# A change to a kernel

A Trainium2 kernel in Tile. Each change is traced through the code before it is run; then its result is given, and at the end why.

## The inputs

From the reference program:

~~~python
D_MODEL = 1024
BATCH = 1
SEQ = 512
DEPTH = 2
CHUNK = 64
D_MIX = D_MODEL
D_ATTN = D_MIX // 2
D_RG = D_MIX // 4
D_S5 = D_MIX - D_ATTN - D_RG
ATTN_HEAD_DIM = 64
ATTN_HEADS = D_ATTN // ATTN_HEAD_DIM
N_PREV_CHUNKS = 8
BAND = (N_PREV_CHUNKS + 1) * CHUNK
REL_CLIP = 128
RG_CONV_WIDTH = 4
RG_BLOCKS = 4
RG_BLOCK_DIM = D_RG // RG_BLOCKS
RG_C = 8.0
S5_GROUP_DIM = 16
S5_GROUPS = D_S5 // S5_GROUP_DIM
S5_STATE = 64
D_IN = 3 * D_ATTN + 2 * D_RG + D_S5
FFN_DIM = 2816
N_EXPERTS = 8
TOP_K = 2
EXPERT_DIM = 2816
EXPERT_BLOCK = 128
N_DENSE = (DEPTH + 1) // 2
N_MOE = DEPTH // 2
EPS = 1e-6
kernel_name = "hybrid_chunk_attn_rglru_s5_moe"
_first_inputs = setup_inputs
_narrow_inputs = setup_inputs
~~~

The reference program's inputs, by name, type and shape:

~~~text
x: float32 [1, 512, 1024]
norm_mix_g: float32 [2, 1024]
w_in: float32 [2, 1024, 2304]
attn_rel_bias: float32 [2, 8, 257]
rg_conv_w: float32 [2, 4, 256]
rg_conv_b: float32 [2, 256]
rg_wx: float32 [2, 4, 64, 64]
rg_bx: float32 [2, 256]
rg_wa: float32 [2, 4, 64, 64]
rg_ba: float32 [2, 256]
rg_lambda: float32 [2, 256]
s5_a_re: float32 [2, 16, 64]
s5_a_im: float32 [2, 16, 64]
s5_log_dt: float32 [2, 16]
s5_b_re: float32 [2, 16, 64, 16]
s5_b_im: float32 [2, 16, 64, 16]
s5_c_re: float32 [2, 16, 16, 64]
s5_c_im: float32 [2, 16, 16, 64]
s5_d: float32 [2, 256]
s5_w_glu: float32 [2, 256, 256]
g_group: float32 [2, 1024]
w_out: float32 [2, 1024, 1024]
norm_ffn_g: float32 [2, 1024]
ffn_w1: float32 [1, 1024, 2816]
ffn_w3: float32 [1, 1024, 2816]
ffn_w2: float32 [1, 2816, 1024]
moe_router: float32 [1, 1024, 8]
moe_w1: float32 [1, 8, 1024, 2816]
moe_w3: float32 [1, 8, 1024, 2816]
moe_w2: float32 [1, 8, 2816, 1024]
final_norm_g: float32 [1024]
~~~

## The kernel

This version passes the check below. Parts that the changes do not touch are left out, as marked.

~~~python
import math
from contextlib import ExitStack
import numpy as np
import concourse.bass as bass
import concourse.tile as tile
from concourse import mybir
from concourse.bass import ds
from concourse._compat import with_exitstack
F32 = mybir.dt.float32
F16 = mybir.dt.float16
I32 = mybir.dt.int32
U32 = mybir.dt.uint32
AF = mybir.ActivationFunctionType
OP = mybir.AluOpType
SP = mybir.EngineType.SP
S = 512
D = 1024
NB = S // 128
KD = D // 128
H = 8
FF = 2816
NF = FF // 128
NE = 8
NG = 16
WS = 1024.0
AS = 16.0
GS = 4.0
QS = 0.25
VS = 16.0
PS = 1024.0
OS = VS * PS
OUT_S = 1.0 / (WS * AS)
EPS = 1e-6
PAIRS = [(0, 7), (1, 6), (2, 5), (3, 4)]
VARS = [[(248, 64), (288, 56), (330, 72)],
# ... lines 36 to 38 left out
NV = 3
NP_ = len(PAIRS)
TOP = [max(n[i] for n in VARS[p]) for i in range(2) for p in range(NP_)]
CAPS = TOP[:4] + TOP[:3:-1]
LOW = [min(n[i] for n in VARS[p]) for i in range(2) for p in range(NP_)]
KEPT = [q for q in range(NE) if q % NP_ < NP_ - 1]
BASE = [sum(TOP[i] for i in KEPT if i < q) for q in range(NE)]
OVB = sum(TOP[q] for q in KEPT)
NI = 336
# ... lines 48 to 61 left out
AHEAD = 4
HI_AHEAD = 6
RAW_BUFS = 8
GEN_BUFS = 5
FETCH0 = 4
WH_BUFS = 8
WL_BUFS = 6
T4_BUFS = 24
T2_BUFS = 12
MAXOV = _max_overflow_blocks()
ZROW = OVB + 128 * MAXOV
ROWS = ZROW + 128
ORDER = [(
# ... lines 75 to 87 left out
UNIT = {"pu.": 4, "px.": 6, "pg.": 8, "q.": 10, "k.": 11}
# ... lines 89 to 91 left out
def tile_trunk(ctx: ExitStack, tc: tile.TileContext, a: dict, out: bass.AP, dbg=None, upto=99):
    nc = tc.nc
    dbg = dbg or {}
    V, A, P, T, SY = nc.vector, nc.scalar, nc.gpsimd, nc.tensor, nc.sync
    cpool = ctx.enter_context(tc.tile_pool(name="cpool", bufs=1))
    smp = ctx.enter_context(tc.tile_pool(name="smp", bufs=4))
    early = ctx.enter_context(ExitStack())
    t4p = early.enter_context(tc.tile_pool(name="t4p", bufs=T4_BUFS))
    t2p = early.enter_context(tc.tile_pool(name="t2p", bufs=T2_BUFS))
    psp = ctx.enter_context(tc.tile_pool(name="psp", bufs=8, space=bass.MemoryType.PSUM))
    drp = ctx.enter_context(tc.tile_pool(name="drp", bufs=1, space=bass.MemoryType.DRAM))
    ctx.enter_context(tc.manual_schedule())
    def t4(shape, dt=F32, name="t"):
        return t4p.tile(shape, dt, tag="t4", name=name)
    def t2(shape, dt=F32, name="s"):
        return t2p.tile(shape, dt, tag="t2", name=name)
    def bank(shape=None, name="ps"):
        return psp.tile(shape or [128, 512], F32, tag="b", name=name)
    def sm(cols, dt=F32, name="sm", bufs=4, tag=None):
        return smp.tile([128, cols], dt, tag=tag or f"sm{name}{cols}", name=name, bufs=bufs)
    def dump(name, ap):
        if name in dbg:
            P.dma_start(dbg[name], ap)
    xt = [cpool.tile([128, D], F32, name=f"x{b}") for b in range(NB)]
    cst = cpool.tile([128, a["cst"].shape[1]], F32, name="cst")
# ... lines 117 to 123 left out
    s5p = cpool.tile([128, 3, 16], F32, name="s5p")
    rgp = cpool.tile([128, 2, 2, 8], F32, name="rgp")
    gcol = cpool.tile([128, 2, 2, 2], F32, name="gcol")
    pcn = cpool.tile([128, 3, 16], F32, name="pcn")
# ... lines 128 to 130 left out
    def load_gain(key, ap, q=A):
        gb[key] = t4([128, D], name=f"g{key}")
        q.dma_start(gb[key], bass.AP(tensor=ap.tensor, offset=ap.offset, ap=[[0, 128], [1, D]]))
# ... lines 134 to 138 left out
    def late_loads():
        A.dma_start(rgp, a["rgp"])
        A.dma_start(gcol, a["gcol"])
        A.dma_start(cst[:, 128:], a["cst"][:, 128:])
    units = []
    raws = [cpool.tile([128, 1024], F32, name=f"raw{i}") for i in range(RAW_BUFS)]
    whs = [cpool.tile([128, 1024], F16, name=f"wh{i}") for i in range(WH_BUFS)]
    wls = [cpool.tile([128, 1024], F16, name=f"wl{i}") for i in range(WL_BUFS)]
    W = Ctx()
    W.n_dma = W.n_hi = W.n_lo = W.pos = W.base = 0
    def w_add(src, n, to=None):
        for o in range(0, n, 1024):
            units.append((src, o, min(1024, n - o), to))
    def w_pump(most=1 << 30):
        while W.n_dma < min(most, len(units)) and W.n_dma - W.n_lo < RAW_BUFS:
            src, o, n, _ = units[W.n_dma]
            SY.dma_start(w_raw(W.n_dma), src(o, n) if callable(src) else src[:, o:o + n])
            W.n_dma += 1
    def w_raw(u):
        return raws[u % RAW_BUFS][:, :units[u][2]]
    def w_hi():
        u = W.n_hi
        if units[u][3] is None:
            A.activation(whs[u % WH_BUFS][:, :units[u][2]], w_raw(u), AF.Copy, scale=WS)
        W.n_hi += 1
# ... lines 164 to 173 left out
        V.scalar_tensor_tensor(lo, w_raw(u), WS, h, op0=OP.mult, op1=OP.subtract)
        W.n_lo += 1
        w_pump()
    def w_ahead(n, nh=0):
        def ok(u, last):
            return u < min(last, len(units)) and units[u][3] is None and u < W.n_dma
        while ok(W.n_lo, min(W.pos + n, W.base + WL_BUFS)):
            w_lo()
        while ok(W.n_hi, min(W.pos + nh, W.base + WH_BUFS)):
            w_hi()
    def w_take(n=1, ahead=AHEAD, hi=HI_AHEAD):
        W.base = W.pos
        w_ahead(n - 1 + ahead, n - 1 + hi)
        r = range(W.pos, W.pos + n)
        assert W.n_lo >= W.pos + n
        W.pos += n
        return [(whs[u % WH_BUFS], wls[u % WL_BUFS]) for u in r]
    def w_get():
        return w_take()[0]
    def w_to(dst):
        assert W.n_lo == W.pos and units[W.n_lo][3] is not None
        w_lo(dst)
        W.pos += 1
        W.base = W.pos
# ... lines 198 to 214 left out
    w_pump()
    def rsqrt_col(ss, n, inv, tagn):
        v = sm(n, name="rv")
        P.tensor_scalar(v, ss, inv, EPS, op0=OP.mult, op1=OP.add)
        y = sm(n, name=f"rw{tagn}")
        P.tensor_tensor(y, v, pcn[:, 0, 0:n], op=OP.pow)
        return y
    def mul(o, x, y, e=None):
        (e or V).tensor_tensor(o, x, y, op=OP.mult)
    def add(o, x, y, e=None):
        (e or V).tensor_tensor(o, x, y, op=OP.add)
    def sub(o, x, y, e=None):
        (e or V).tensor_tensor(o, x, y, op=OP.subtract)
    tcount = [0]
    def tv(n, dt=F32):
        tcount[0] += 1
        return smp.tile([128, n], dt, tag=f"tv{n}_{dt}", name=f"tv{tcount[0]}", bufs=18)
    RND = 12582912.0
    def fma(o, x, c, y, n):
        t = tv(n)
        P.tensor_scalar(t, x, c, None, op0=OP.mult)
        add(o, t, y, P)
    def horner(x, coef, last, n):
        y = tv(n)
        P.tensor_scalar(y, x, coef[0], coef[1], op0=OP.mult, op1=OP.add)
        for c in coef[2:]:
            mul(y, y, x, P)
            P.tensor_scalar(y, y, c, None, op0=OP.add)
        if last is not None:
            mul(y, y, last, P)
        return y
    def vexp(o, x, n):
        P.tensor_tensor(o, pcn[:, 1, 0:n], x, op=OP.pow)
    def vrcp(o, x, n):
        P.tensor_tensor(o, x, pcn[:, 2, 0:n], op=OP.pow)
    def vround(k):
        P.tensor_scalar(k, k, RND, None, op0=OP.add)
        P.tensor_scalar(k, k, RND, None, op0=OP.subtract)
# ... lines 253 to 293 left out
    NP = 16
    are, aim, ldt = s5p[:, 0], s5p[:, 1], s5p[:, 2]
    pc = cpool.tile([128, 16, NP], F32, name="pc")
    dt_, ex, sn, cs, a_re, a_im, f_re, f_im, r8, c8, s8 = (pc[:, i] for i in range(11))
    sp4 = cpool.tile([128, 2, 2, 2], F32, name="sp4")
    rgh = cpool.tile([128, 2, 2, 2], F32, name="rgh")
    sp_xr, sp_yi = tv(NP), tv(NP)
    def small_params():
        vexp(dt_, ldt, NP)
        mul(sp_xr, are, dt_, P)
        mul(sp_yi, aim, dt_, P)
# ... lines 305 to 341 left out
        P.tensor_scalar(z, lv, 0.0, None, op0=OP.max)
        P.tensor_scalar(ng, lv, 0.0, None, op0=OP.min)
# ... lines 344 to 346 left out
        P.tensor_scalar(d2, z, 2.0, None, op0=OP.add)
# ... lines 348 to 351 left out
        P.tensor_scalar(lv, lv, 0.0, None, op0=OP.max)
# ... lines 353 to 357 left out
    def cmul(o_re, o_im, x_re, x_im, y_re, y_im, tmp, e):
        t1, t2 = tmp
        mul(t1, x_re, y_re, e)
        mul(t2, x_im, y_im, e)
        sub(o_re, t1, t2, e)
        mul(t1, x_re, y_im, e)
        mul(t2, x_im, y_re, e)
        add(o_im, t1, t2, e)
    def s5_prep(l):
        Z = Ctx()
# ... lines 368 to 393 left out
        def a1(e=V):
            Z.wb = [t4([128, 8, 8, 16], name=f"wb{i}") for i in range(2)]
            tm = [t4([128, 8, 8, 16], name=f"wbt{i}") for i in range(2)]
            cmul(Z.wb[0], Z.wb[1], big(Z.bb[:, 0]), big(Z.bb[:, 1]), pwb(0, 0), pwb(1, 0), tm, e)
        def a2(e=P):
            Z.ca = [t4([128, 8, 8, 16], name=f"ca{i}") for i in range(2)]
            t1, t2_ = [t4([128, 8, 8, 16], name=f"cat{i}") for i in range(2)]
            cr, ci = Z.bc[:, :, 2], Z.nci
            mul(t1, big(cr), pwb(0, 1), e)
            mul(t2_, big(ci), pwb(1, 1), e)
            add(Z.ca[0], t1, t2_, e)
            mul(t1, big(ci), pwb(0, 1), e)
            mul(t2_, big(cr), pwb(1, 1), e)
            sub(Z.ca[1], t1, t2_, e)
        def a3(e=P):
# ... lines 409 to 411 left out
            E = Z.E
# ... lines 413 to 432 left out
        def a4():
            Z.wbT = [t4([128, 8, 128], name=f"wbT{i}") for i in range(2)]
            for i in range(2):
                for h in range(2):
                    ps = bank([128, 4, 128])
                    for q in range(4):
                        T.transpose(ps[:, q], Z.wb[i][:, 4 * h + q].rearrange("p s c -> p (s c)"), ident)
                    A.activation(Z.wbT[i][:, 4 * h:4 * h + 4], ps, AF.Copy)
            Z.wb = None
# ... lines 442 to 460 left out
        def a6():
            Z.wt = [t4([128, 8, 128], name=f"wt{i}") for i in range(2)]
            for i in range(2):
                P.memset(Z.wt[i], 0.0)
        def a7():
            for i in range(2):
                for k in range(8):
                    A.dma_start(Z.wt[i][16 * k:16 * k + 16, :, 16 * (7 - k):128],
                                Z.K[i][:, :, 0:k + 1].rearrange("p g l c -> p g (l c)"))
            Z.K = None
        Z.steps = [a0, a1, a2, a3, a4, a5, a6, a7]
        return Z
    def mm3(ps, wh, wl, xh, xl, start, stop):
        T.matmul(ps, wh, xh, start=start, stop=False)
        T.matmul(ps, wh, xl, start=False, stop=False)
        T.matmul(ps, wl, xh, start=False, stop=stop)
    def mm3t(ps, xh, xl, wh, wl, start, stop):
        T.matmul(ps, xh, wh, start=start, stop=False)
        T.matmul(ps, xh, wl, start=False, stop=False)
        T.matmul(ps, xl, wh, start=False, stop=stop)
    def split_ps(h, lo, ps, scale):
        A.activation(h, ps, AF.Copy, scale=scale)
        V.scalar_tensor_tensor(lo, ps, scale, h, op0=OP.mult, op1=OP.subtract)
    def norm1(b, g):
        ss = sm(1, name="ss")
        u = t4([128, D], name="u")
        A.activation(u, xt[b], AF.Square, accum_out=ss)
        r = rsqrt_col(ss, 1, 1.0 / D, "n")
        V.scalar_tensor_tensor(u, xt[b], r, g, op0=OP.mult, op1=OP.mult)
        return u
    def norm2(b, u, uh, ul):
        for hf in range(2):
            ps = bank([128, 4, 128])
            for q in range(4):
                T.transpose(ps[:, q], u[:, (4 * hf + q) * 128:(4 * hf + q + 1) * 128], ident)
            split_ps(uh[hf][:, :, b * 128:(b + 1) * 128], ul[hf][:, :, b * 128:(b + 1) * 128], ps, AS)
    def alloc_u(name):
        return [t4([128, 4, 512], F16, name=f"{name}{i}") for i in range(2)]
    def mixer(l, Z, side, n1, n2, u0, n3=lambda b: None):
        st = Ctx()
        uh, ul = alloc_u("uh"), alloc_u("ul")
        us_d = drp.tile([256, 8, 64], F32, name=f"usd{l}")
        ys_d = drp.tile([256, 8, 64], F32, name=f"ysd{l}")
        def load_small():
            st.rgw = t2([128, 2, 2, 128], name="rgw")
            A.dma_start(st.rgw, a["rgw"][l])
            st.wg = t2([128, 2, 256], name="wg")
            A.dma_start(st.wg, a["wglu"][l])
            st.ga = t2([128, 512], name="ga_")
            g = a["g_group"][l]
            A.dma_start(st.ga, bass.AP(tensor=g.tensor, offset=g.offset, ap=[[0, 128], [1, 512]]))
        def proj_v(b, ws, c0, ps):
            m = slice(b * 128, b * 128 + 128)
            for c, (wh, wl) in enumerate(ws, c0):
                for k in range(KD):
                    w = slice(k * 128, k * 128 + 128)
                    mm3t(ps[:, c * 128:(c + 1) * 128], uh[k // 4][:, k % 4, m], ul[k // 4][:, k % 4, m], wh[:, w], wl[:, w],
                         k == 0, k == KD - 1)
            if c0:
                o = st.v[b // 2][:, b % 2]
                split_ps(o[:, :, 0], o[:, :, 1], ps.rearrange("p (h d) -> p h d", h=H), OUT_S * VS)
        def proj(out=None, scale=OUT_S, rr=None, fn=AF.Copy):
            wh, wl = w_get()
            ps = bank()
            for k in range(KD):
                w = slice(k * 128, k * 128 + 128)
                mm3(ps, wh[:, w], wl[:, w], uh[k // 4][:, k % 4], ul[k // 4][:, k % 4], k == 0, k == KD - 1)
            if out is None:
                return ps
            A.activation(out, rr(ps) if rr else ps, fn, scale=scale)
        def rg_conv(i):
            if i == 0:
                st.xc = t4([128, 2, 512], name="xc")
            w = rgp[:, l, i]
            o = st.xc[:, i]
            x0 = st.xr[:, i]
            V.tensor_scalar(o, x0, w[:, 3:4], w[:, 4:5], op0=OP.mult, op1=OP.add)
            for k in (2, 1, 0):
                d = 3 - k
                V.scalar_tensor_tensor(o[:, d:512], x0[:, 0:512 - d], w[:, k:k + 1], o[:, d:512], op0=OP.mult, op1=OP.add)
            if i:
                st.xr = None
        def rg_gates(gi):
            t = t4([128, 2, 512], name="tg")
            if gi:
                st.ta = t
            else:
                st.tx = t
            for i in range(2):
                ps = bank()
                T.matmul(ps, st.rgw[:, gi, i], st.xc[:, i], start=True, stop=True)
                A.activation(t[:, i], ps, AF.Tanh, scale=0.5, bias=rgh[:, l, i, gi:gi + 1])
        def rg_a():
            st.a = t4([128, 2, 512], name="ga")
            for i in range(2):
                A.activation(st.a[:, i], st.ta[:, i], AF.Exp, scale=sp4[:, l, i, 1:2], bias=sp4[:, l, i, 1:2])
            for i in range(2):
                A.activation(st.ta[:, i], st.ta[:, i], AF.Tanh, scale=sp4[:, l, i, 0:1], bias=sp4[:, l, i, 0:1])
            V.scalar_tensor_tensor(st.tx, st.tx, 1.0, st.xc, op0=OP.add, op1=OP.mult)
            mul(st.xc, st.a, st.a, P)
        def rg_b():
            V.scalar_tensor_tensor(st.ta, st.xc, 1.0, st.ta, op0=OP.add, op1=OP.mult)
            A.activation(st.ta, st.ta, AF.Sqrt)
        def rg_scan():
            V.scalar_tensor_tensor(st.tx, st.tx, 0.5, st.ta, op0=OP.mult, op1=OP.mult)
            for i in range(2):
                V.tensor_tensor_scan(st.xc[:, i], st.a[:, i], st.tx[:, i], 0.0, op0=OP.mult, op1=OP.add)
            mul(st.gate, st.xc, st.gate, P)
            st.tx = st.a = st.ta = st.xc = None
        def fnorm(y, gi, k0, half):
            F = Ctx()
            def f1():
                F.sq = t4([128, 2, 512], name="sq")
                A.activation(F.sq, y(), AF.Square)
            def f2():
                ps = bank([128, 512])
                for b in range(NB):
                    for i in range(2):
                        T.matmul(ps[:, b:b + 1], F.sq[:, i, b * 128:(b + 1) * 128], ones[:, 0:1], start=(i == 0), stop=(i == 1))
                ss = sm(4, name="fss")
                V.tensor_copy(ss, ps[:, 0:4])
                r = rsqrt_col(ss, 4, half * half / 256.0, "f")
                F.r2 = sm(4, name="fr2")
                V.tensor_scalar(F.r2, r, half * AS, None, op0=OP.mult)
            def f3():
                if k0 == 0:
                    st.mh[1] = t4([128, 4, 512], F16, name="mh1")
                    st.ml[1] = t4([128, 4, 512], F16, name="ml1")
                pr = bank([128, 512])
                for b in range(NB):
                    T.matmul(pr[:, b * 128:(b + 1) * 128], F.r2[:, b:b + 1].to_broadcast([128, 128]), ident, start=True, stop=True)
                for i in range(2):
                    V.scalar_tensor_tensor(F.sq[:, i], y()[:, i], gcol[:, l, gi, i:i + 1], pr, op0=OP.mult, op1=OP.mult)
                A.activation(st.mh[1][:, k0:k0 + 2], F.sq, AF.Copy)
                sub(st.ml[1][:, k0:k0 + 2], F.sq, st.mh[1][:, k0:k0 + 2])
            return f1, f2, f3
        def s5_out():
            A.dma_start(us_d.rearrange("(h p) s c -> p h s c", h=2), st.us)
        def s5_in():
            st.U = t4([128, NG, 64], name="U")
            src = us_d.rearrange("(g ch) s c -> s ch g c", ch=16)
            for k in range(8):
                A.dma_start(st.U[16 * k:16 * k + 16], src[7 - k])
        def s5_state():
            hb = []
            for i in range(2):
                ps = bank([128, 8, 64])
                for g in range(NG):
                    r = slice(64 * (g % 2), 64 * (g % 2) + 64)
                    T.matmul(ps[r, g // 2], Z.wbT[i][:, g // 2, r], st.U[:, g], start=True, stop=True)
                hb.append(ps)
# ... lines 612 to 620 left out
        def s5_scan():
            rr = Z.R.rearrange("p j c -> p (j c)")
            tm = st.dm
            for i in range(2):
                V.tensor_tensor_scan(tm[i][:, 1].rearrange("p j c -> p (j c)"), rr,
                                     tm[i][:, 0].rearrange("p j c -> p (j c)"), 0.0, op0=OP.mult, op1=OP.add)
            st.sp = t4([128, 2, 8, 64], name="s5p_")
            P.memset(st.sp[:, :, :, 0:1], 0.0)
            er, ei = Z.E[:, 0, :, 0:63], Z.E[:, 1, :, 0:63]
            sr, si = tm[0][:, 1, :, 0:63], tm[1][:, 1, :, 0:63]
            cmul(st.sp[:, 0, :, 1:64], st.sp[:, 1, :, 1:64], sr, si, er, ei, (tm[0][:, 0, :, 0:63], tm[1][:, 0, :, 0:63]), P)
            st.dm = None
        def s5_y(par):
# ... lines 634 to 636 left out
            if True:
                ps = bank([128, 8, 64])
                r = slice(64 * par, 64 * par + 64)
                for jj in range(8):
                    T.matmul(ps[:, jj], Z.wt[par][:, jj], st.U[:, 2 * jj + par], start=True, stop=False)
# ... lines 642 to 647 left out
        def s5_back1():
            dst = ys_d.rearrange("(g ch) s c -> s ch g c", ch=16)
            for s in range(8):
                A.dma_start(dst[s], st.ys[16 * s:16 * s + 16])
        def s5_back2():
            st.yT = t4([128, 2, 512], name="yT")
            A.dma_start(st.yT, ys_d.rearrange("(h p) s c -> p h (s c)", h=2))
        def s5_glu(i):
            if i == 0:
                st.y2 = t4([128, 2, 512], name="y2")
            if True:
# ... lines 659 to 661 left out
                tg = t2([128, 512], name="tg")
                A.activation(tg, ps, AF.Tanh, scale=0.5)
                yv = st.y2[:, i].rearrange("p (c s) -> p s c", s=8)
                V.scalar_tensor_tensor(yv, tg.rearrange("p (s c) -> p s c", s=8), 1.0,
# ... lines 666 to 669 left out
        def load_bias(hp):
            t = t4([128, 2, 512], name="bias")
            A.dma_start(t, a["bias"][l, hp])
            bias[hp] = t
        def att_s(u):
# ... lines 675 to 680 left out
            for s in range(2):
                r = slice(64 * s, 64 * s + 64)
                ps = bank()
                m = slice(qb * 128, qb * 128 + 128)
                T.matmul(ps[:, :n], st.q[hp][:, s, m], st.kh[hp][:, s, 0:n], start=True, stop=False)
                T.matmul(ps[:, :n], st.q[hp][r, s, m], st.kl[hp // 2][r, hp % 2, 0:n], start=False, stop=True)
                V.tensor_tensor_reduce(sc[:, s, :n], ps[:, :n], bias[hp][:, s, 512 - n:512], 1.0, -3.0e38,
                                       op0=OP.add, op1=OP.max, accum_out=mx[:, s:s + 1])
            if qb == NB - 1:
                del st.q[hp], st.kh[hp]
# ... lines 691 to 693 left out
            for s in range(2):
                A.activation(sc[:, s, :n], sc[:, s, :n], AF.Exp, bias=nm[:, s:s + 1], accum_out=sl[:, s:s + 1])
            AT[u] = (sc, sl)
        def att_t(u):
            hp, qb = divmod(u, 4)
            n = 128 * (qb + 1)
            sc, sl = AT[u]
            pT = (t2 if qb < 2 else t4)([128, 2, 2, 256 if qb < 2 else 512], F16, name="pT")
            for s in range(2):
                ps = bank()
                for kb in range(qb + 1):
                    T.transpose(ps[:, kb * 128:(kb + 1) * 128], sc[:, s, kb * 128:(kb + 1) * 128], ident)
                split_ps(pT[:, s, 0, :n], pT[:, s, 1, :n], ps[:, :n], PS)
            V.reciprocal(sl, sl)
            AT[u] = (pT, sl)
        def att_pv(u):
# ... lines 710 to 714 left out
            for s in range(2):
                for kb in range(qb + 1):
                    m = slice(kb * 128, kb * 128 + 128)
                    v = st.v[kb // 2][:, kb % 2, 2 * hp + s]
                    T.matmul(po[:, s], pT[:, s, 0, m], v, start=(kb == 0), stop=False)
# ... lines 720 to 724 left out
        def att_o1(qb):
            ss = sm(1, name="ss")
            o = t2([128, 512], name="o")
            A.activation(o, osb[qb], AF.Square, accum_out=ss)
            r = rsqrt_col(ss, 1, 1.0 / (512 * OS * OS), "n")
            V.scalar_tensor_tensor(o, osb[qb], r, st.ga, op0=OP.mult, op1=OP.mult)
            osb[qb] = o
        def att_o2(qb):
            if qb == 0:
                st.mh[0] = t4([128, 4, 512], F16, name="mh0")
                st.ml[0] = t4([128, 4, 512], F16, name="ml0")
            ps = bank([128, 4, 128])
            o = osb.pop(qb)
            for q in range(4):
                T.transpose(ps[:, q], o[:, q * 128:(q + 1) * 128], ident)
            split_ps(st.mh[0][:, :, qb * 128:(qb + 1) * 128], st.ml[0][:, :, qb * 128:(qb + 1) * 128], ps, AS / OS)
        wo = []
        def load_wo():
            t = t4([128, 2, D], F16, name="wo")
            w_to((t[:, 0], t[:, 1]))
            wo.append(t)
        wops = {}
        def w_out(b, hf, part=None):
            c = slice(hf * 512, hf * 512 + 512)
            m = slice(b * 128, b * 128 + 128)
            if part != 1:
                wops[b, hf] = bank()
            for k in range(KD) if part is None else range(4 * part, 4 * part + 4):
                i = 1 - k // 4
                mm3t(wops[b, hf], st.mh[i][:, k % 4, m], st.ml[i][:, k % 4, m], wo[k][:, 0, c], wo[k][:, 1, c],
                     k == 0, k == KD - 1)
            if part != 0:
                V.scalar_tensor_tensor(xt[b][:, c], wops.pop((b, hf)), OUT_S, xt[b][:, c], op0=OP.mult, op1=OP.add)
        def run(key):
            for f in side.pop(key, []):
                f()
        st.v = [t4([128, 2, H, 2, 64], F16, name=f"v{i}") for i in range(2)]
        g = gb["mix", l]
        u = u0
        for b in (0, 1):
            if b not in u:
                u[b] = norm1(b, g)
        run("start")
# ... lines 768 to 772 left out
        for b in range(NB):
# ... lines 774 to 776 left out
            proj_v(b, ws, 0, pv[b])
            if b < 2 and b + 2 not in u:
                u[b + 2] = norm1(b + 2, g)
            run(("v", b))
# ... lines 781 to 788 left out
        st.q, st.kh, st.kl = {}, {}, {}
        def pu(i):
            if i == 0:
                st.us = t4([128, 2, 8, 64], name="us")
            proj(st.us[:, i].rearrange("p s c -> p c s"), rr=lambda ps: ps.rearrange("p (c s) -> p c s", s=8))
        def px(i):
            if i == 0:
                st.xr = t4([128, 2, 512], name="xr")
            proj(st.xr[:, i])
        def pg(i):
            if i == 0:
                st.gate = t4([128, 2, 512], name="gate")
            proj(st.gate[:, i], fn=AF.Gelu_apprx_tanh)
        def qk(i, isk):
            ps = proj()
            half = (slice(0, 64), slice(64, 128))
            sc = OUT_S * QS if isk else OUT_S * 0.125 / QS
            if isk:
                h = st.kh[i] = t2([128, 2, 512], F16, name="kh")
                if i % 2 == 0:
                    st.kl[i // 2] = t2([128, 2, 512], F16, name="kl")
                lo = st.kl[i // 2][:, i % 2]
                for s in range(2):
                    A.activation(h[half[s], s], ps[half[s]], AF.Copy, scale=sc)
                for s in range(2):
                    V.scalar_tensor_tensor(lo[half[s]], ps[half[s]], sc, h[half[s], s], op0=OP.mult, op1=OP.subtract)
                for s in range(2):
                    V.tensor_copy(h[half[1 - s], s], h[half[s], s])
            else:
                h = st.q[i] = t2([128, 2, 512], F16, name="q")
                for s in range(2):
                    A.activation(h[half[s], s], ps[half[s]], AF.Copy, scale=sc)
                for s in range(2):
                    V.scalar_tensor_tensor(h[half[1 - s], s], ps[half[s]], sc, h[half[s], s], op0=OP.mult, op1=OP.subtract)
        st.mh, st.ml = [None, None], [None, None]
# ... lines 824 to 827 left out
        def un1(b):
            u[b] = n1(b)
        acts = dict(pu=pu, px=px, pg=pg, so=s5_out, si=s5_in, c=rg_conv, z=rg_gates, ra=rg_a, S=att_s, T=att_t, V=att_pv, q=q, k=k, b=load_bias, rb=rg_b, rs=rg_scan, s1=s5_state, s2=s5_scan, s3=s5_y,
                    s4=s5_back1, s5=s5_back2, g=s5_glu, f1=f1, f2=f2, f3=f3, e1=e1, e2=e2, e3=e3, wo=load_wo, o=att_o1, t=att_o2,
                    W=w_out, n=un1, N=lambda b: n2(b, u.pop(b)), r=n3, x=lambda i: side[i](), wa=lambda: w_ahead(AHEAD, HI_AHEAD))
# ... lines 833 to 837 left out
    def make_norm(key, l, tok=None):
        def n1(b):
            u = norm1(b, gb[key, l])
            if tok is not None:
                t = raws[4 + b].bitcast(F16).rearrange("p (i d) -> p i d", i=2)
                tok.append(t)
                A.activation(t[:, 0], u, AF.Copy, scale=AS)
                V.scalar_tensor_tensor(t[:, 1], u, AS, t[:, 0], op0=OP.mult, op1=OP.subtract)
            return u
        def n2(b, u):
            if b == 0:
                hh["h"], hh["l"] = alloc_u("fh"), alloc_u("fl")
            norm2(b, u, hh["h"], hh["l"])
# ... lines 851 to 858 left out
    for b in range(NB):
        dump(f"xm0_{b}", xt[b])
    if upto < 1:
        return
    y_d = drp.tile([ROWS, D], F32, name="y_d")
# ... lines 864 to 871 left out
    def ffn_dense():
        gh, gl = [], []
        def evac(f, pp):
            if f % 4 == 0:
                gh.append(t4([128, 4, 512], F16, name="gh"))
                gl.append(t4([128, 4, 512], F16, name="gl"))
            sl = t2([128, 512], name="slu")
            A.activation(sl, pp[0], AF.Silu, scale=OUT_S)
            V.scalar_tensor_tensor(sl, pp[1], OUT_S * GS, sl, op0=OP.mult, op1=OP.mult)
            A.activation(gh[-1][:, f % 4], sl, AF.Copy)
            sub(gl[-1][:, f % 4], sl, gh[-1][:, f % 4])
        def half(ps, ws, c):
            wh, wl = ws
            for k in range(KD):
                w = slice(k * 128, k * 128 + 128)
                mm3(ps[:, c], wh[:, w], wl[:, w], hh["h"][k // 4][:, k % 4, c], hh["l"][k // 4][:, k % 4, c], k == 0, k == KD - 1)
        lo, hi, al = slice(0, 256), slice(256, 512), slice(0, 512)
        for f in range(NF):
            pp = [bank(), bank()]
            if f == 0:
                ws = w_take(2)
                for m in range(2):
                    half(pp[m], ws[m], lo)
                n2(2, u.pop(2))
                n2(3, u.pop(3))
                for m in range(2):
                    half(pp[m], ws[m], hi)
            else:
                for m in range(2):
# ... lines 901 to 905 left out
        sc = 1.0 / (GS * WS)
        for dt in range(KD):
            ws = w_take(3)
            cd = slice(dt * 128, dt * 128 + 128)
            for b in range(NB):
                ps = bank([128, 128])
                m = slice(b * 128, b * 128 + 128)
                for f in range(NF):
                    wh, wl = ws[f // 8]
                    c = slice((f % 8) * 128, (f % 8) * 128 + 128)
                    mm3t(ps, gh[f // 4][:, f % 4, m], gl[f // 4][:, f % 4, m], wh[:, c], wl[:, c], f == 0, f == NF - 1)
                V.scalar_tensor_tensor(xt[b][:, cd], ps, sc, xt[b][:, cd], op0=OP.mult, op1=OP.add)
                if dt == KD - 1:
                    u1[b] = norm1(b, gb["mix", 1])
            if dt == 4:
                load_gain(("mix", 1), a["norm_mix_g"][1])
    ffn_dense()
    for b in range(NB):
        dump(f"xf0_{b}", xt[b])
    if upto < 2:
        return
    def ctile(name, shape, dt=F32):
        return cpool.tile([128] + shape, dt, name=name)
    rt = ctile("rt", [KD, NE])
    P.dma_start(rt, a["router"])
    rth = ctile("rth", [2, KD, NE], F16)
    A.activation(rth[:, 0], rt, AF.Copy, scale=WS)
    V.scalar_tensor_tensor(rth[:, 1], rt, WS, rth[:, 0], op0=OP.mult, op1=OP.subtract)
    tri16 = ctile("tri16", [3, 128], F16)
# ... lines 935 to 944 left out
    def route(b):
        ps = bank([128, NE])
        m = slice(b * 128, b * 128 + 128)
        for k in range(KD):
            mm3t(ps, hh["h"][k // 4][:, k % 4, m], hh["l"][k // 4][:, k % 4, m], rth[:, 0, k], rth[:, 1, k], k == 0, k == KD - 1)
        V.max(mx[:, b], ps)
        V.max_index(ix[:, b], mx[:, b], ps)
        V.tensor_copy(ixf[:, b], ix[:, b, 0:2])
        V.tensor_tensor(oh[:, b], i8.unsqueeze(1).to_broadcast([128, 2, NE]), ixf[:, b].unsqueeze(2).to_broadcast([128, 2, NE]), op=OP.is_equal)
        add(m16[:, b], oh[:, b, 0], oh[:, b, 1])
# ... lines 955 to 963 left out
    for b in range(NB):
        dump(f"xm1_{b}", xt[b])
    if upto < 3:
        return
    hh["h"] = hh["l"] = None
    sub(gt[:, 2], mx[:, :, 1], mx[:, :, 0], P)
    A.activation(gt[:, 2], gt[:, 2], AF.Exp, scale=OUT_S)
    P.tensor_scalar(gt[:, 0], gt[:, 2], 1.0, None, op0=OP.add)
    P.tensor_tensor(gt[:, 0], gt[:, 0], pcn[:, 2, 0:NB], op=OP.pow)
# ... lines 973 to 984 left out
    mp = ctx.enter_context(tc.tile_pool(name="mp", bufs=1))
    genp = ctx.enter_context(tc.tile_pool(name="genp", bufs=GEN_BUFS))
    def mtile(name, shape, dt=F32):
        return mp.tile([128] + shape, dt, name=name)
    def gen(shape, dt=F32, name="gen"):
        return genp.tile([128] + shape, dt, tag="gen", name=name)
# ... lines 991 to 995 left out
    def ld13(r, f):
        w_add(lambda o, n: a["mw13"][ds(es[r], 1), f, :, o:o + n].rearrange("a p c -> p (a c)"), 2048)
    def ld2(r, c):
        w_add(lambda o, n: a["mw2"][ds(es[r], 1), c, :, o:o + n].rearrange("a p c -> p (a c)"), FF)
# ... lines 1000 to 1002 left out
    for pair in PAIRS:
        for f in range(NF):
            for r in pair:
                ld13(r, f)
        for c in range(KD):
            for r in pair:
                ld2(r, c)
    w_pump()
    cs, er = mtile("cs", [8]), mtile("er", [8])
    def arrange(dst, src):
        V.tensor_copy(dst[:, 0:4], src[:, 0:4])
        for i in range(4):
            V.tensor_copy(dst[:, 4 + i:5 + i], src[:, 7 - i:8 - i])
    arrange(er, cix)
    eq = mtile("eq", [8, NE])
    V.tensor_tensor(eq, er.unsqueeze(2).to_broadcast([128, 8, NE]), i8.unsqueeze(1).to_broadcast([128, 8, NE]), op=OP.is_equal)
    posm = mtile("posm", [NB, NE])
    V.scalar_tensor_tensor(posm, psr, 1.0, m16, op0=OP.add, op1=OP.mult)
    tp = mtile("tp", [NB, 8, NE])
    posq = mtile("posq", [NB, 8])
    V.tensor_tensor(tp, posm.unsqueeze(2).to_broadcast([128, NB, 8, NE]), eq.unsqueeze(1).to_broadcast([128, NB, 8, NE]), op=OP.mult)
    V.tensor_reduce(posq, tp, axis=mybir.AxisListType.X, op=OP.add)
    xgs = [mtile(f"xg{i}", [16 * max(TOP[p] + TOP[4 + p] for p in range(i, NP_, 2))], F16) for i in range(2)]
    gbuf = mtile("gbuf", [2 * NF * max(TOP[p] + TOP[4 + p] for p in range(NP_))], F16)
    ohb = mtile("ohb", [NB * max(TOP[p] + TOP[4 + p] for p in range(NP_))], F16)
    def carve(buf, off, k, n):
        return buf[:, off:off + k * n].rearrange("p (k n) -> p k n", k=k)
    def place(p, i):
        return TOP[p] if i else 0
    class Expert:
        def __init__(self, N, xg, g):
            self.N, self.xg, self.g = N, xg, g
            self.two = N > 256
            self.nblk = next(k for k in range(1, 9) if N % k == 0 and N // k <= 128)
            self.rows = N // self.nblk
        def banks(self):
            if self.two:
                return [bank()[:, :self.N] for _ in range(2)]
            t = bank([128, 2, 256])
            return [t[:, i, :self.N] for i in range(2)]
        def gather(self, d, oh_, low=V.tensor_copy):
            ps = self.banks()
            for i in range(2):
                for b in range(NB):
                    T.matmul(ps[i], tok[b][:, i, d * 128:(d + 1) * 128], oh_[:, b], start=(b == 0), stop=(b == NB - 1))
            A.activation(self.xg[0][:, d], ps[0], AF.Copy)
            low(self.xg[1][:, d], ps[1])
        def up(self, f, get):
            N = self.N
            ps = self.banks()
            for m in range(2):
                wh, wl = get()
                for k in range(KD):
                    w = slice(k * 128, k * 128 + 128)
                    mm3(ps[m], wh[:, w], wl[:, w], self.xg[0][:, k], self.xg[1][:, k], k == 0, k == KD - 1)
            sg = sgp()
            gh, gl = self.g
            A.activation(sg[:, 0, :N], ps[0], AF.Silu, scale=OUT_S)
            V.scalar_tensor_tensor(sg[:, 1, :N], ps[1], OUT_S * GS, sg[:, 0, :N], op0=OP.mult, op1=OP.mult)
            A.activation(gh[:, f], sg[:, 1, :N], AF.Copy)
            sub(gl[:, f], sg[:, 1, :N], gh[:, f], P)
        def down(self, dt, get):
            N = self.N
            ps = bank()
            for f in range(NF):
                if f % 8 == 0:
                    wh, wl = get()
                c = slice((f % 8) * 128, (f % 8) * 128 + 128)
                gh, gl = self.g
                mm3(ps[:, :N], wh[:, c], wl[:, c], gh[:, f], gl[:, f], f == 0, f == NF - 1)
            self.yt = ytp()
            A.activation(self.yt[:, :N], ps[:, :N], AF.Copy, scale=1.0 / (GS * WS))
        def turn(self):
            ps = bank([128, 4, 128])
            for i in range(self.nblk):
                T.transpose(ps[:self.rows, i], self.yt[:, i * self.rows:(i + 1) * self.rows], ident)
            return ps[:self.rows, :self.nblk]
        def back(self, dt, dst):
            ps = self.turn()
            c = slice((dt % 2) * 128, (dt % 2) * 128 + 128)
            if dt % 2 == 0:
                self.y = gen([self.nblk, 256], name="y")
            V.tensor_copy(self.y[:self.rows, :, c], ps)
            if dt % 2:
                P.dma_start(dst(slice((dt // 2) * 256, (dt // 2) * 256 + 256)).rearrange("(i r) d -> r i d", r=self.rows), self.y[:self.rows])
    def sgp():
        return mp.tile([128, 2, max(TOP)], F32, tag="sg", name="sg", bufs=3)
    def ytp():
        return mp.tile([128, max(TOP)], F32, tag="yt", name="yt", bufs=2)
    def ohv(p, i):
        n = TOP[i * NP_ + p]
        return carve(ohb, NB * place(p, i), NB, n)
    def xgv(p, i, n):
        t = TOP[i * NP_ + p]
        o = 16 * place(p, i)
        return [carve(xgs[p % 2], o + 8 * t * j, 8, t)[:, :, :n] for j in range(2)]
    def onehot(p, i, b):
        q = i * NP_ + p
        V.tensor_scalar(ohv(p, i)[:, b], iota1[:, :TOP[q]], posq[:, b, q:q + 1], None, op0=OP.is_equal)
    def gathers(p, d, low=V.tensor_copy):
        for i in range(2):
            n = TOP[i * NP_ + p]
            Expert(n, xgv(p, i, n), None).gather(d, ohv(p, i), low)
# ... lines 1106 to 1113 left out
    V.tensor_tensor(fit, bq(cs, NV), caps_c, op=OP.is_le)
# ... lines 1115 to 1129 left out
    V.tensor_tensor(te, cbk.unsqueeze(3).to_broadcast([128, 3, 8, NE]), eq.unsqueeze(1).to_broadcast([128, 3, 8, NE]), op=OP.mult)
# ... lines 1131 to 1134 left out
    V.tensor_scalar(nb, ov, 0.0, None, op0=OP.is_gt)
# ... lines 1136 to 1139 left out
    w_ahead(2, 2)
    for d in range(4, KD):
        if d == KD - 1:
            _, ctls = nc.values_load_multi_w_load_instructions(ctl[0:1, 0:5], min_val=0, max_val=max(NV, MAXOV))
        gathers(0, d, A.copy if d < 6 else V.tensor_copy)
# ... lines 1145 to 1150 left out
    slot = mtile("slot", [NB, 2])
# ... lines 1152 to 1155 left out
        V.tensor_scalar(dl, ost, 128.0, float(OVB), op0=OP.mult, op1=OP.add)
        sub(dl, dl, ecap)
        add(so, pos, bq(dl, NB))
        V.tensor_tensor(sl, pos, bq(ecap, NB), op=OP.is_ge)
# ... lines 1160 to 1166 left out
        V.tensor_reduce(slot, ts, axis=mybir.AxisListType.X, op=OP.add)
        V.tensor_copy(sloti, slot)
    def blocks():
        ib = iota[:, 0:MAXOV].unsqueeze(2).to_broadcast([128, MAXOV, NE])
        V.tensor_tensor(ob[:, 0], ib, bq(ost, MAXOV), op=OP.is_ge)
        V.tensor_tensor(ob[:, 1], ib, bq(cum, MAXOV), op=OP.is_lt)
        mul(ob[:, 0], ob[:, 0], ob[:, 1])
        mul(ob[:, 0], ob[:, 0], bq(i8, MAXOV))
        V.tensor_reduce(obf, ob[:, 0], axis=mybir.AxisListType.X, op=OP.add)
        V.tensor_copy(obe, obf)
    ctr = mtile("ctr", [1])
    V.memset(ctr, float(OVB))
    def beyond(it):
# ... lines 1180 to 1182 left out
        rel = mp.tile([128, NB, 2], F32, name="rel")
        V.tensor_scalar(rel, slot, ctr, None, op0=OP.subtract)
        x = Expert(128, [carve(xgs[1], 1024 * i, 8, 128) for i in range(2)], [carve(gbuf, 128 * NF * i, NF, 128) for i in range(2)])
        o2 = gen([2, NB, 128], F16, name="o2")
        for b in range(NB):
            V.tensor_scalar(o2[:, 0, b], iota[:, :128], rel[:, b, 0:1], None, op0=OP.is_equal)
            V.scalar_tensor_tensor(o2[:, 1, b], iota[:, :128], rel[:, b, 1:2], o2[:, 0, b], op0=OP.is_equal, op1=OP.add)
        for d in range(KD):
            x.gather(d, o2[:, 1])
        o2 = None
        jobs = [(a["mw13"], f, o, 1024) for f in range(NF) for o in (0, 1024)]
        jobs += [(a["mw2"], c, o, n) for c in range(KD) for o, n in ((0, 1024), (1024, 1024), (2048, 768))]
        ahead = []
        def get():
            while jobs and len(ahead) < 2:
                src, c, o, n = jobs.pop(0)
                r = gen([1024], name="rawo")
                SY.dma_start(r[:, :n], src[ds(e, 1), c, :, o:o + n].rearrange("a p c -> p (a c)"))
                ahead.append((r, n))
            r, n = ahead.pop(0)
            t = gen([2, 1024], F16, name="hlo")
            A.activation(t[:, 0, :n], r[:, :n], AF.Copy, scale=WS)
            V.scalar_tensor_tensor(t[:, 1, :n], r[:, :n], WS, t[:, 0, :n], op0=OP.mult, op1=OP.subtract)
            return t[:, 0], t[:, 1]
        for f in range(NF):
            x.up(f, get)
        for dt in range(KD):
            x.down(dt, get)
            x.back(dt, lambda c: y_d[ds(it * 128 + OVB, 128), c])
        V.tensor_scalar(ctr, ctr, 128.0, None, op0=OP.add)
# ... lines 1213 to 1215 left out
    def pair_last(p, ex):
        YS = 16.0
        load = gen([D], name="gfin")
        g = a["final_norm_g"]
        A.dma_start(load, bass.AP(tensor=g.tensor, offset=g.offset, ap=[[0, 128], [1, D]]))
        oT = mp.tile([128, 2, 2, S], F16, name="oT", tag="oT")
        ge = mp.tile([128, 2, NB], F32, name="ge", tag="ge")
        ssq = mp.tile([128, 2, NB], F32, name="ssq", tag="ssq")
        def setup():
            for i in range(2):
                o = ohv(p, i)
                for j in range(2):
                    ps = bank()
                    for b in range(NB):
                        T.matmul(ps[:ex[i].rows, b * 128:(b + 1) * 128], o[:, b, j * ex[i].rows:(j + 1) * ex[i].rows],
                                 tri16[:, 2], start=True, stop=True)
                    V.tensor_copy(oT[:ex[i].rows, i, j], ps[:ex[i].rows])
        def gates():
            tg = mp.tile([128, NB, 2, NE], F32, name="tg", tag="tg")
            te = mp.tile([128, NB, NE], F32, name="tge", tag="tge")
            for k in range(2):
                mul(tg[:, :, k], oh[:, :, k], gt[:, k].unsqueeze(2).to_broadcast([128, NB, NE]))
            add(te, tg[:, :, 0], tg[:, :, 1])
            for i in range(2):
                mul(tg[:, :, i], te, eq[:, i * NP_ + p].unsqueeze(1).to_broadcast([128, NB, NE]))
                V.tensor_reduce(ge[:, i], tg[:, :, i], axis=mybir.AxisListType.X, op=OP.add)
            V.tensor_scalar(ge, ge, 1.0 / YS, None, op0=OP.mult)
        yg = {}
        def fetch(b, k):
            yg[b, k] = gen([D], name="yg")
            P.indirect_dma_start(out=yg[b, k], out_offset=None, in_=y_d[:, :],
                                 in_offset=bass.IndirectOffsetOnAxis(ap=sloti[:, b, k:k + 1], axis=0))
        def scale(b, k):
            A.activation(yg[b, k], yg[b, k], AF.Copy, scale=gt[:, k, b:b + 1])
        def merge(b, k):
            add(xt[b], yg.pop((b, k)), xt[b], P)
        st = Ctx()
        def back(i, dt):
            ps = ex[i].turn()
            r = ex[i].rows
            if dt % 2 == 0 and i == 0:
                st.yh = gen([2, 2, 2, 256], F16, name="yh")
            c = slice((dt % 2) * 128, (dt % 2) * 128 + 128)
            A.activation(st.yh[:r, i, 0, :, c], ps, AF.Copy, scale=YS)
            V.scalar_tensor_tensor(st.yh[:r, i, 1, :, c], ps, YS, st.yh[:r, i, 0, :, c], op0=OP.mult, op1=OP.subtract)
        def combine(c0, n, b, yh):
            ps = bank([128, 2, 256])
            m = slice(b * 128, b * 128 + 128)
            c = slice(c0 % 256, c0 % 256 + n)
            for i in range(2):
                r = ex[i].rows
                for t, (h, j) in enumerate(((0, 0), (0, 1), (1, 0), (1, 1))):
                    T.matmul(ps[:, i, :n], oT[:r, i, j, m], yh[:r, i, h, j, c], start=(t == 0), stop=(t == 3))
            c = slice(c0, c0 + n)
            for i in range(2):
                V.scalar_tensor_tensor(xt[b][:, c], ps[:, i, :n], ge[:, i, b:b + 1], xt[b][:, c], op0=OP.mult, op1=OP.add)
        steps = {1: [setup], 2: [gates]}
        keys = [(b, k) for b in range(NB) for k in range(2)]
        dsteps = {}
        for n, key in enumerate(keys):
            dsteps.setdefault(FETCH0 + n, []).append(lambda key=key: fetch(*key))
            dsteps.setdefault(FETCH0 + 2 + n, []).append(lambda key=key: scale(*key))
            dsteps.setdefault(FETCH0 + 2 + n, []).append(lambda key=key: merge(*key))
        for f in range(NF):
            for x in ex:
                x.up(f, w_get)
            for fn in steps.pop(f, []):
                fn()
        last = None
        todo = []
        for dt in range(KD):
            for i, x in enumerate(ex):
                x.down(dt, w_get)
                if last is not None:
                    back(*last)
                    if last[0] and last[1] == KD - 2:
                        todo = [(last[1] * 128, 128, b, st.yh) for b in range(NB)]
                    elif last[0] and last[1] % 2:
                        todo = [(last[1] * 128 - 128, 256, b, st.yh) for b in range(NB)]
                last = (i, dt)
                for _ in range(2 if dt < KD - 1 else 4):
                    if todo:
                        combine(*todo.pop(0))
                for fn in dsteps.pop(2 * dt + i, []):
                    fn()
        back(*last)
        n0 = D - 128
        lo, hi = slice(0, n0), slice(n0, D)
        of = [gen([D], name="of") for b in range(NB)]
        for b in range(NB):
            A.activation(of[b][:, lo], xt[b][:, lo], AF.Square, accum_out=ssq[:, 0, b:b + 1])
            mul(of[b][:, lo], xt[b][:, lo], load[:, lo], P)
        for b in range(NB):
            combine(n0, 128, b, st.yh)
            A.activation(of[b][:, hi], xt[b][:, hi], AF.Square, accum_out=ssq[:, 1, b:b + 1])
            add(ssq[:, 0, b:b + 1], ssq[:, 0, b:b + 1], ssq[:, 1, b:b + 1])
            r = rsqrt_col(ssq[:, 0, b:b + 1], 1, 1.0 / D, "n")
            V.scalar_tensor_tensor(of[b][:, hi], xt[b][:, hi], r, load[:, hi], op0=OP.mult, op1=OP.mult)
            A.activation(of[b][:, lo], of[b][:, lo], AF.Copy, scale=r)
            SY.dma_start(out[b * 128:(b + 1) * 128], of[b])
    def pair(p, v):
        late = {3: slots} if p == 0 else {}
        n = VARS[p][v]
        ex = []
        off = 0
        for i in range(2):
            g = [carve(gbuf, off + NF * n[i] * j, NF, n[i]) for j in range(2)]
            off += 2 * NF * n[i]
            ex.append(Expert(n[i], xgv(p, i, n[i]), g))
        if p == NP_ - 1:
            return pair_last(p, ex)
        for f in range(NF):
            for x in ex:
                x.up(f, w_get)
            if NF - 11 < f < NF - 2:
                onehot(p + 1, *divmod(f - NF + 10, NB))
            if f in late:
                late[f]()
        last = None
        def back(i, dt):
            o, m = BASE[i * NP_ + p], n[i]
            ex[i].back(dt, lambda c: y_d[o:o + m, c])
        for dt in range(KD):
            for i, x in enumerate(ex):
                x.down(dt, w_get)
                if last is not None:
                    back(*last)
                last = (i, dt)
            gathers(p + 1, dt)
        back(*last)
    def choose(p, v):
        if v == len(VARS[p]) - 1:
            pair(p, v)
            return dict(W.__dict__)
        start = dict(W.__dict__)
        with tc.If(ctls[p] < v + 1) as c:
            pair(p, v)
        end = dict(W.__dict__)
        W.__dict__.update(start)
        with c.Else():
            other = choose(p, v + 1)
        assert end == other
        return end
    for p in range(NP_):
        choose(p, 0)
def _skew_index():
    i = np.arange(128)[:, None]
    j = np.arange(512)[None, :]
    return np.clip(i + 384 - j, -128, 128) + 128
def pack(inputs):
# ... lines 1366 to 1374 left out
    def w13(w1, w3):
        n = w1.shape[0]
        t = np.stack([w1.reshape(n, 8, 128, NF, 128), w3.reshape(n, 8, 128, NF, 128)], axis=1)
        return c(t.transpose(0, 4, 3, 1, 2, 5)).reshape(n, NF, 128, 2048)
    def w2(w_):
        n = w_.shape[0]
        return c(w_.reshape(n, NF, 128, 8, 128).transpose(0, 3, 2, 1, 4)).reshape(n, 8, 128, FF)
# ... lines 1382 to 1395 left out
    for i, k in enumerate(("rg_wx", "rg_wa")):
        for b in range(4):
            r = slice(64 * (b % 2), 64 * (b % 2) + 64)
            g[:, r, i, b // 2, r] = f[k][:, b]
    o["rgw"] = g
# ... lines 1401 to 1423 left out
def kernel(**inputs):
    import concourse.bacc as _bacc
    from concourse.bass_utils import run_bass_kernel_spmd as _run
    arrays = pack(inputs)
    nc = _bacc.Bacc("TRN2", target_bir_lowering=False, num_devices=1)
    aps = {k: nc.dram_tensor(k, v.shape, mybir.dt.from_np(v.dtype), kind="ExternalInput").ap() for k, v in arrays.items()}
    out = nc.dram_tensor("out", (S, D), F32, kind="ExternalOutput").ap()
    with tile.TileContext(nc) as tc:
        tile_trunk(tc, aps, out)
    r = _run(nc, [arrays], core_ids=[0])
    return r.results[0]["out"].reshape(1, S, D)
~~~

## The check

Each version is built for the chip and then run in the instruction-level simulator with its race detector on. The run must end, and the outputs must be finite and agree with the reference within bounds. A version can fail by a data race, a semaphore race, a deadlock, NaN or inf, wrong values, a read of memory that it has not written, or a refusal by the build. The simulator fills memory that was never written with NaN and refuses most reads of bytes that still belong to an earlier tile. Tile gives a tile its slot at its first write; tiles of one tag take their slots in the order in which the code first writes them, while other ready work may be reordered; a deadlock over slots is found when the kernel is built. The race detector takes semaphore waits and drains, with what follows from them, as order. Queue order serves between TensorE's matmuls and transposes, except in the row-tile case below; on another engine it does not order a compute instruction's write after an earlier compute instruction's read, whatever the distance. It also counts as data races, when nothing orders them, two engines on one PSUM bank and 32-partition quadrant, reads included; two matmuls from different row tiles of one tiling mode into one bank and quadrant; and two Pool instructions in which different Q7 cores both read or both write the same 16 partitions, the cores being counted from each operand's start partition. A wait on an engine's compute instruction covers its earlier compute instructions. Most reads of SBUF or PSUM bytes last written under another tensor's name are refused, padding included.

## Change 1, to the kernel above

~~~diff
--- before.py
+++ after.py
@@ -1283,6 +1283,8 @@
                 fn()
         last = None
         todo = []
+        n0 = D - 256
+        of = []
         for dt in range(KD):
             for i, x in enumerate(ex):
                 x.down(dt, w_get)
@@ -1298,21 +1300,26 @@
                         combine(*todo.pop(0))
                 for fn in dsteps.pop(2 * dt + i, []):
                     fn()
+                if dt >= KD - 2 and not todo and not of:
+                    of = [xgs[1 - p % 2][:, 2 * D * i:2 * D * (i + 1)].bitcast(F32) for i in range(NB - 1)] + [gen([D], name="of")]
+                    sq = ohb[:, :2 * n0].bitcast(F32)
+                    for b in range(NB):
+                        mul(of[b][:, :n0], xt[b][:, :n0], load[:, :n0], P)
+                    for b in range(NB):
+                        A.activation(sq, xt[b][:, :n0], AF.Square, accum_out=ssq[:, 0, b:b + 1])
         back(*last)
-        n0 = D - 128
-        lo, hi = slice(0, n0), slice(n0, D)
-        of = [gen([D], name="of") for b in range(NB)]
         for b in range(NB):
-            A.activation(of[b][:, lo], xt[b][:, lo], AF.Square, accum_out=ssq[:, 0, b:b + 1])
-            mul(of[b][:, lo], xt[b][:, lo], load[:, lo], P)
-        for b in range(NB):
-            combine(n0, 128, b, st.yh)
-            A.activation(of[b][:, hi], xt[b][:, hi], AF.Square, accum_out=ssq[:, 1, b:b + 1])
-            add(ssq[:, 0, b:b + 1], ssq[:, 0, b:b + 1], ssq[:, 1, b:b + 1])
-            r = rsqrt_col(ssq[:, 0, b:b + 1], 1, 1.0 / D, "n")
-            V.scalar_tensor_tensor(of[b][:, hi], xt[b][:, hi], r, load[:, hi], op0=OP.mult, op1=OP.mult)
-            A.activation(of[b][:, lo], of[b][:, lo], AF.Copy, scale=r)
-            SY.dma_start(out[b * 128:(b + 1) * 128], of[b])
+            combine(D - 128, 128, b, st.yh)
+            A.activation(sq[:, :D - n0], xt[b][:, n0:], AF.Square, accum_out=ssq[:, 1, b:b + 1])
+        for h in range(2):
+            c = slice(2 * h, 2 * h + 2)
+            add(ssq[:, 0, c], ssq[:, 0, c], ssq[:, 1, c])
+            r = rsqrt_col(ssq[:, 0, c], 2, 1.0 / D, "n")
+            for i in range(2):
+                b = 2 * h + i
+                V.scalar_tensor_tensor(of[b][:, n0:], xt[b][:, n0:], r[:, i:i + 1], load[:, n0:], op0=OP.mult, op1=OP.mult)
+                A.activation(of[b][:, :n0], of[b][:, :n0], AF.Copy, scale=r[:, i:i + 1])
+                SY.dma_start(out[b * 128:(b + 1) * 128], of[b])
     def pair(p, v):
         late = {3: slots} if p == 0 else {}
         n = VARS[p][v]
~~~

### Trace

1. The diff, hunk by hunk.
 - Hunk 1: `n0 = D - 256` (768, formerly 896) and `of = []` move ahead of the down loop in `pair_last`.
 - Hunk 2, in the loop: once `dt >= KD - 2 and not todo and not of`, three output tiles become F32 views of `xgs[1 - p % 2]`, the fourth is a `gen` tile, and `sq` is an F32 view of `ohb`. Four Pool multiplies and four ScalarE squares run on columns 0..767.
 - Hunk 2, tail: the four `gen` tiles of the old tail go. Four `combine(D - 128, 128, ...)` calls with squares of columns 768..1023 come first, then two groups of two blocks with `rsqrt_col(..., 2, ...)`, the scaling and the output DMA.

2. When does the new block run, and are columns 0..767 of `xt` final then? By hand:
 - At dt=2, 4 and 6 with i=0, `last` is (1,1), (1,3), (1,5), so `todo` gets 256 columns from 0, 256 and 512.
 - At dt=6, i=0 two of the four entries are popped. The test sees two left and is false.
 - At dt=6, i=1, `back(0,6)` runs, the last two are popped, and `todo` is empty.
 - `dsteps` key 13 runs next, before the test. FETCH0=4, so fetch keys are 4..11 and scale/merge keys 6..13. Key 13 holds the merge of (3,1), the eighth and last.
 - The test is then true, and only once, because `of` is filled.
 All combines below 768 and all merges precede it in program order, so the values are final.

3. Are the remaining columns counted once? At dt=7, i=0, `last` is (1,6), so `todo` gets (768,128) for four blocks, and all four are popped since the count there is 4. The tail runs `back(1,7)` and `combine(896,128)`. The tail squares cover `xt[b][:, 768:]`, 256 columns, into `sq[:, :256]`. 768+256=1024, and each half goes to its own `ssq` row. The sum is complete.

4. Is `xgs[0]` large enough and idle? For p=3, `1 - p % 2` is 0. Its width is 16 times a maximum that includes pair 0: TOP[0]=max(248,288,330)=330 and TOP[4]=max(64,56,72)=72, so at least 16*402=6432 F16 elements. The views end at 2*1024*3=6144. Pair 3 reads `xgv(3, ...)`, which is `xgs[1]`; the last user of `xgs[0]` is pair 2's `up`. Pair 2's `gathers(3, d)` writes `xgs[1]`. `beyond` also names `xgs[1]`. No live data is overwritten, and Tile keeps the semaphores for the write after those reads.

5. Is `ohb` large enough and idle? Its width is at least 4*402=1608 F16, and `sq` takes 1536, which gives 768 F32. The last readers are the `setup` matmuls at f=1, which copy the one-hots into `oT`; `combine` reads only `oT`. ScalarE's write is thus behind `setup` on the TensorE, ordered by Tile's tracking of the same tile. `sq` is never read, so its earlier F16 contents do not matter. The overwrites of it are all ScalarE instructions on one tracked tile.

6. Could an unwritten or foreign byte be read from `of`? Pool writes 0..767 through `mul(of[b][:, :n0], ...)`, VectorE writes 768..1023 with `scalar_tensor_tensor`, ScalarE rescales 0..767 in place, and the DMA reads all 1024. Every byte is written before the DMA, through the same view of the same tile. For b=3 the `gen` tile has the same writers.

7. Slots of the tag `gen`, five of them. At the new point live tiles are `gfin`, the `yh` first written in `back(0,6)`, and perhaps the previous `yh` and the last `yg`. The previous `yh` is freed by combine matmuls already issued, and the last `yg` by a merge already issued. One `of` therefore finds a slot without needing any later instruction. The old tail asked for four beside `gfin` and `yh`, six in total. That count resolves because the sixth waits only on the TensorE's matmuls on `yh`, which could proceed. The new demand is lower, so no slot cycle appears.

8. Does the early block make a cycle between engines? ScalarE's squares wait on VectorE's combines and on Pool's merges; the merges wait on scales earlier on ScalarE and on fetches earlier in the program. `x.down(7)` later needs ScalarE for `yt`, which lies behind the squares, but nothing the squares need lies behind `down(7)`. All edges point backward. PSUM: the tail takes four banks from eight through `combine`, each freed by VectorE, which waits on nothing later.

9. Races with the dt=7 work. VectorE's combines at 768..895 write columns that the early squares and multiplies do not read; those read :768. The tail's reads at 768: follow the last combine under Tile's semaphores. Pool's new multiplies start at partition 0 on all three operands, as do the merges, so each core keeps its own 16 partitions; the Trainium skill's page "GPSIMD Engine Reference" warns only where another core's partitions are read. No operand of them is in PSUM, and Tile supplies dependencies anyway.

10. Is the grouped normalisation correct? `c` is 0:2 then 2:4, `ssq[:, 0, c]` is two adjacent columns, and `pcn[:, 0, 0:2]` lies inside its 16. The factor `r[:, i:i+1]` pairs with b=2*h+i: 0,1 then 2,3. It reads the sums written by ScalarE's accumulator outputs and then VectorE's add. Each is a [128,1] pointer scalar in F32, legal for VectorE and ScalarE.

11. Space and legality. The two-column `rv` and `rwn` tags add two small tags of four buffers, about 256 bytes per partition with padding; the total cannot be formed because lines are left out. The F32 views start at offsets of 0, 4096 and 8192 bytes, and 0 in `ohb`, all multiples of 4 from the tile start, which satisfies the operand alignment rule on the Trainium skill's SBUF page. `lo` and `hi` have no remaining user in `pair_last`; `sq` is bound before the tail. The comprehension's `i` does not disturb the loop's `i`. `W` is not touched, so `assert end == other` is unaffected.

12. Left out: the other entries of VARS, `beyond` and `slots` in part. The other entries can only raise the buffer maxima. The riskiest new access is the write of F32 results over `xgs[0]` and `ohb` while pair 3 still runs; it closes on `xgv` choosing `xgs[p % 2]`, which is `xgs[1]`, and on `setup` having moved the one-hots to `oT`. No fault was met, so the forecast is that the version passes, with the small space growth and the unseen lines as the remaining doubt.

Verdict before the run: it passes the check (chance of passing: 89 in 100).

### Result

The version passed the check.

## Why change 1 passed

A near version deadlocked:

~~~text
DeadlockException: Deadlock detected!
Tile of_53309 (needed by I-53314, InstTensorTensor from kernel.py::223) is waiting for a slot of tag 'gen' of pool 'genp' (bufs=5); all of that tag's slots are held by gfin_49291, of_53306, of_53307, of_53308, yh_53279.
If the tiles on a line above must be live at the same time, raise bufs= for their tag or give some of them another tag.
  line 1438, in kernel: with tile.TileContext(nc) as tc:
~~~

From that version to this one:

~~~diff
--- before.py
+++ after.py
@@ -1302,6 +1302,6 @@
                     fn()
                 if dt >= KD - 2 and not todo and not of:
-                    of = [gen([D], name="of") for b in range(NB)]
-                    sq = gen([n0], name="sq")
+                    of = [xgs[1 - p % 2][:, 2 * D * i:2 * D * (i + 1)].bitcast(F32) for i in range(NB - 1)] + [gen([D], name="of")]
+                    sq = ohb[:, :2 * n0].bitcast(F32)
                     for b in range(NB):
                         mul(of[b][:, :n0], xt[b][:, :n0], load[:, :n0], P)
~~~

The easiest place to break was the slot count of tag `gen` (five slots) at the block now moved into the down loop. There `gfin` is live to the tail, and the `yh` first written in `back(0,6)` is live until the last `combine(D - 128, ...)`. Printed code adds one tile, `[gen([D], name="of")]`; the other three outputs are views of `xgs[1 - p % 2]`, and `sq` is a view of `ohb`. Three of five slots are then needed, besides older tiles whose readers are already issued.

The near version asked for four `of` and `sq`. Its message shows `gfin`, three `of` and `yh` holding all five slots while the Pool multiply waits for the fourth `of`. Likely closure of the cycle: `sq` gets its slot after that `of`; the squares write `sq` on ScalarE; `x.down(7)`'s `yt` copy and `back(1,7)` lie behind them on that engine; `yh` is freed only by the combines that follow. The message prints the holders, not these links.

The rule is the checker's: a tile takes its slot at first write, in code order within a tag. The old tail needed six, but its block came after `back(*last)`, so the matmuls reading `yh` could run and free it. The borrowed buffers are idle: pair 3 reads `xgs[1]`, and `setup` moved the one-hots to `oT`.

On a chip. No chip run of this version is shown, and a pass in the simulator leaves that open.

The trace in hindsight. Steps 7 and 8 decided it: step 7 counts the `gen` tiles and explains the old tail's six against five slots, and step 8 notes that `x.down(7)` needs ScalarE behind the squares, while nothing the squares need lies behind it. Recounted: 6432 against 6144 elements, 1608 against 1536, merge key 13, columns 768 plus 256. Step 12 calls the writes over `xgs[0]` and `ohb` the riskiest; the near version's message points to the slots instead, which step 7 had closed. Left-out lines touched step 4 (`beyond`) and step 12 (the rest of `VARS`). The pass settles, for the simulator, the open doubts over space and, on the executed paths only, over those lines.

To carry over. When a block that allocates tiles of one tag moves ahead of the last readers of another tile of that tag, count the slots live at the new point, and check whether freeing one needs work queued behind the block.
